# A change to a kernel

A Trainium2 kernel in Tile. Each change is traced through the code before it is run; then its result is given, and at the end why.

## The inputs

From the reference program:

~~~python
D_MODEL = 1024
BATCH = 1
SEQ = 1024
DEPTH = 1
CHUNK = 64
LEFT_CHUNKS = 8
BAND = (LEFT_CHUNKS + 1) * CHUNK
ATT_HEADS = 8
ATT_HEAD_DIM = 64
ATT_WIDTH = ATT_HEADS * ATT_HEAD_DIM
MAX_REL_DIST = 128
SGU_CHUNK = 128
SGU_GROUPS = 4
SGU_WIDTH = 512
SGU_GROUP_DIM = SGU_WIDTH // SGU_GROUPS
N_BRANCHES = 2
IN_WIDTH = 3 * ATT_WIDTH + 2 * SGU_WIDTH + N_BRANCHES * D_MODEL
D_FF = -(-(8 * D_MODEL) // (3 * 256)) * 256
EPS = 1e-6
_first_inputs = first_inputs
_narrow_inputs = first_inputs
D_PLE = 256
M_HEADS = 4
M_HEAD_DIM = 128
M_WIDTH = M_HEADS * M_HEAD_DIM
M_CONV = 5
M_CHUNK = 64
N_GATE = 4 * M_HEADS
A_HEADS = 8
A_KV_HEADS = 2
A_HEAD_DIM = 64
A_WIDTH = A_HEADS * A_HEAD_DIM
A_KV_WIDTH = A_KV_HEADS * A_HEAD_DIM
A_GROUP = A_HEADS // A_KV_HEADS
WINDOW = 128
A_BLOCK = 128
MIX_WIDTH = M_WIDTH + A_WIDTH
IN_WIDTH_2 = 4 * M_WIDTH + N_GATE + A_WIDTH + 2 * A_KV_WIDTH
D_FF_2 = ((-(-8 * D_MODEL // 3) + 255) // 256) * 256
ALPHA = (2 * DEPTH) ** 0.25
KW = 16
def setup_inputs(seed=0):
    out = dict(first_inputs(seed))
    for name, value in second_inputs(seed + 1).items():
        if name != "x":
            out[name + "_2"] = value
    for name, value in third_inputs(seed + 2).items():
        if name != "x":
            out[name + "_3"] = value
    return out
def setup_inputs(seed=0):
    import zlib
    import numpy as np
    out = dict(_drawn_inputs(seed))
    spreads = {}
    factors = {'conv_b_2': 35.832}
    for name, (base, spread) in spreads.items():
        noise = np.random.default_rng([zlib.crc32(name.encode()), seed]).standard_normal(out[name].shape)
        drawn = base * np.exp(spread * noise) if base else spread * noise
        out[name] = __import__('jax').numpy.asarray(drawn.astype(out[name].dtype))
    for name, factor in factors.items():
        out[name] = (out[name] * factor).astype(out[name].dtype)
    return out
~~~

## The kernel

This version passes the check below. Parts that the changes do not touch are left out, as marked.

~~~python
import math
from contextlib import ExitStack
import numpy as np
import concourse.bass as bass
import concourse.tile as tile
from concourse import mybir
from concourse._compat import with_exitstack
F32 = mybir.dt.float32
F32R = mybir.dt.float32r
AF = mybir.ActivationFunctionType
ALU = mybir.AluOpType
AX = mybir.AxisListType
PSUM = bass.MemoryType.PSUM
DRAM = bass.MemoryType.DRAM
P = 128
S = 1024
D = 1024
NT = S // P
KD = D // P
HS = S // 2
F_TILES = 2816 // P
LAST = 4
BIG = 1e30
EPS = 1e-6
@with_exitstack
def kernel_body(ctx: ExitStack, tc: tile.TileContext, a, out, blocks=(1, 2, 3)):
    nc = tc.nc
    mm = nc.tensor.matmul
# ... lines 29 to 32 left out
    def pool(name, bufs=1, space=None, side=None, c=ctx):
        kw = {} if space is None else {"space": space}
        if side:
            kw["side"] = side
        if space is not DRAM:
            kw["reuse_waits"] = "tile"
        return c.enter_context(tc.tile_pool(name=name, bufs=bufs, **kw))
    def f(ap):
        return ap.bitcast(F32)
    def row_bcast(src, n, off=0):
        return bass.AP(tensor=src.tensor, offset=src.offset + off, ap=[[0, P], [1, n]])
# ... lines 44 to 47 left out
    sq_c = const.tile([P, 4, P], F32, name="sq_c")
    nc.scalar.dma_start(sq_c, a["squares"])
    ident = sq_c[:, 0]
    mhalf = const.tile([P, 1], F32, name="mhalf")
    nc.vector.memset(mhalf, -0.5)
    eps_c = const.tile([P, 1], F32, name="eps_c")
    nc.vector.memset(eps_c, EPS)
    cols = const.tile([P, a["cols"].shape[1]], F32, name="cols")
    nc.scalar.dma_start(cols, a["cols"])
    COL = a["col_at"]
    half = const.tile([P, COL["halved"]], F32, name="half")
    nc.vector.tensor_scalar(out=half, in0=cols[:, 0:COL["halved"]], scalar1=0.5, scalar2=None, op0=ALU.mult)
    def col(name, i, src=None):
        o = COL[name] + i
        return (cols if src is None else src)[:, o:o + 1]
    def weight(src, pl=wp, bufs=4):
        raw = wp.tile([P, 1024], F32, name="w_raw", tag="w_raw", bufs=2)
        nc.sync.dma_start(raw, src)
        hi = pl.tile([P, 1024], F32R, name="w_hi", tag="w_hi", bufs=bufs)
        lo = pl.tile([P, 1024], F32R, name="w_lo", tag="w_lo", bufs=bufs)
        nc.vector.tensor_copy(hi, raw)
        nc.gpsimd.tensor_tensor(out=lo, in0=raw, in1=f(hi), op=ALU.subtract)
        return hi, lo
    def mm3(out_, terms, start=True, stop=True):
        n = len(terms)
        for i, ((lh, ll), (rh, rl)) in enumerate(terms):
            mm(out_, lh, rh, start=start and i == 0, stop=False)
            mm(out_, lh, rl, start=False, stop=False)
            mm(out_, ll, rh, start=False, stop=stop and i == n - 1)
    lane, turn = ["any"], [0]
    def mmtile(tag=None, bufs=2, shape=(P, 512)):
        if tag is None:
            tag = lane[0]
            if tag == "any":
                turn[0] += 1
                tag = ("mm", "mf", "mm")[turn[0] % 3]
            bufs = {"mm": 2, "mf": 1, "co": 3}[tag]
            if tag == "co":
                return pl_s[0].tile(list(shape), F32, name=tag, tag=tag, bufs=bufs)
        return ps.tile(list(shape), F32, name=tag, tag=tag, bufs=bufs)
    class on:
        def __init__(self, name):
            self.name = name
        def __enter__(self):
            self.old, lane[0] = lane[0], self.name
        def __exit__(self, *_):
            lane[0] = self.old
    def kslice(w, k, n=P):
        return tuple(t[:, k * n:(k + 1) * n] for t in w)
    def xslice(x, k, c0, c1):
        return tuple(t[:, k, c0:c1] for t in x)
    def fm(w, xh, nk=KD, k0=0, pt=None, start=True, stop=True):
        pt = mmtile() if pt is None else pt
        mm3(pt, [(kslice(w, k0 + k), xslice(xh, k, 0, HS)) for k in range(nk)], start, stop)
        return pt
    def split(hi, lo, src, scale=1.0, bias=None, eng=nc.vector):
        if bias is None:
            act(out=hi, in_=src, func=AF.Copy, scale=scale)
            if scale == 1.0:
                eng.tensor_tensor(out=lo, in0=src, in1=f(hi), op=ALU.subtract)
            else:
                stt(out=lo, in0=src, scalar=scale, in1=f(hi), op0=ALU.mult, op1=ALU.subtract)
        else:
            act(out=hi, in_=src, func=AF.Identity, bias=bias)
            stt(out=lo, in0=src, scalar=bias, in1=f(hi), op0=ALU.add, op1=ALU.subtract)
    def rstd_of(pl, ssum, n, eps, tag="rstd"):
        r = pl.tile([P, 1], F32, name=tag, tag=tag, bufs=4)
        ts(out=r, in0=ssum, scalar1=1.0 / n, scalar2=eps, op0=ALU.mult, op1=ALU.add)
        nc.gpsimd.tensor_tensor(out=r, in0=r, in1=mhalf, op=ALU.pow)
        return r
    def to_fm(xn, x_fm, t, nk=KD):
        hi, lo = x_fm[t // 4]
        c0 = (t % 4) * P
        for g in range(0, nk, 4):
            pt = mmtile("tr", 2)
            for j in range(4):
                nc.tensor.transpose(pt[:, j * P:(j + 1) * P], xn[:, (g + j) * P:(g + j + 1) * P], ident)
            pv = pt.rearrange("p (a b) -> p a b", a=4)
            split(hi[:, g:g + 4, c0:c0 + P], lo[:, g:g + 4, c0:c0 + P], pv)
    def rms_rows(pl, xt, gain, dst, tag="junk"):
        junk = pl.tile([P, D], F32, name="junk", tag=tag, bufs=1)
        ssum = pl.tile([P, 1], F32, name="ssum", tag="ssum", bufs=4)
        act(out=junk, in_=xt, func=AF.Square, accum_out=ssum)
        r = rstd_of(pl, ssum, D, EPS)
        stt(out=dst, in0=xt, scalar=r, in1=gain, op0=ALU.mult, op1=ALU.mult)
    class Staged:
        def __init__(self, *stages):
            self.stages, self.at, self.items = stages, 0, []
        def __call__(self, *item):
            if item:
                self.items.append(item)
            for k in range(len(self.stages) - 1, -1, -1):
                if 0 <= self.at - k < len(self.items):
                    self.stages[k](*self.items[self.at - k])
            self.at += 1
        def flush(self):
            for _ in self.stages[1:]:
                self()
    class FM:
        def __init__(self, parts):
            self.at = [(p_, j) for p_ in parts for j in range(p_.shape[1])]
        def __getitem__(self, idx):
            p_, k, c = idx
            if isinstance(k, slice):
                part, j = self.at[k.start]
                return part[p_, j:j + k.stop - k.start, c]
            part, j = self.at[k]
            return part[p_, j, c]
    def four(t):
        return t.rearrange("p (k c) -> p k c", c=HS)
    def fm_half(unit, tag):
        return tuple(FM([four(unit(f"{tag}{j}{g}")) for g in range(2)]) for j in range(2))
    def units(pl, n, tag="unit"):
        def unit(name):
            return pl.tile([P, 2048], F32R, name=name, tag=tag, bufs=n)
        return unit
    def same(dst, src, hf):
        return dst[:, hf * HS:(hf + 1) * HS], src
    def to_grid(dst, src, hf):
        d = dst.rearrange("p (c r) -> p c r", r=16)[:, :, 8 * hf:8 * hf + 8]
        return d, src.rearrange("p (r c) -> p c r", r=8)
    def same_rev(dst, src, hf):
        return dst[:, (1 - hf) * HS:(2 - hf) * HS], src[:, ::-1]
    def to_grid_rev(dst, src, hf):
        d, s = to_grid(dst, src, 1 - hf)
        return d, s[:, ::-1, ::-1]
    def heads_q(dst, src, hf, bias=None, view=same, eng=nc.vector):
        for h in range(2):
            o = 64 * h
            hi, sv = view(dst[o:o + 64, h], src[o:o + 64], hf)
            lo, _ = view(dst[64 - o:128 - o, h], src[o:o + 64], hf)
            split(hi, lo, sv, bias=None if bias is None else bias[o:o + 64], eng=eng)
    def heads_k(dst, dlo, src, hf, bias=None, view=same, dup=False):
# ... lines 181 to 199 left out
    def heads_v(dst, vt, nb=NT):
        for g in range(0, nb, 4):
            pt = mmtile("tr", 2)
            for j in range(4):
                nc.tensor.transpose(pt[:, j * P:(j + 1) * P], vt[:, (g + j) * P:(g + j + 1) * P], ident)
            pv = pt.rearrange("p (b h d) -> p h b d", b=4, h=2)
            split(dst[:, :, g:g + 4, 0:64], dst[:, :, g:g + 4, 64:128], pv)
    def attend(*args, **kw):
        for _ in attend_steps(*args, **kw):
            pass
    def attend_steps(pl, qs, qh, ks, kl, vs, bias_of, blocks_of, dst_of, smax=640, sink=None,
               act_norm=False, deep=False, rev=False):
        extra = 1 if sink is not None else 0
        for u in range(NT // 2):
# ... lines 214 to 216 left out
            if not act_norm:
                pth, ptl = (pl.tile([P, nb, 2 * P], F32R, name=n, tag=n, bufs=1) for n in ("pth", "ptl"))
            else:
                pth, ptl = (wp.tile([P, nb, 2 * P], F32R, name=n, tag=n, bufs=4) for n in ("w_hi", "w_lo"))
            for z in range(2):
# ... lines 222 to 226 left out
                sp = pl_s[0].tile([P, np_, 512], F32, name="sp", tag="sp", bufs=(3 if deep else 2) if smax < 512 else 1)
# ... lines 228 to 234 left out
                st = pl.tile([P, smax + extra], F32, name="st", tag="st", bufs=3 if act_norm else 2)
                nmax = pl.tile([P, 1], F32, name="nmax", tag="nmax", bufs=4)
# ... lines 237 to 243 left out
                ssum = pl.tile([P, 1], F32, name="ssum", tag="ssum", bufs=4)
# ... lines 245 to 253 left out
                    pt = mmtile("tr", 2)
# ... lines 255 to 259 left out
            pv = mmtile("mm", 2)[:, :2 * P] if deep else pl_s[0].tile([P, 2 * P], F32, name="pv", tag="pv", bufs=1)
# ... lines 261 to 269 left out
            part = pl.tile([64, 2 * P], F32, name="part", tag="part", bufs=1)
# ... lines 271 to 278 left out
    def ffn(pl, x_fm, acc, w_in, w_out, before_last, done, group=2):
        pend = None
        def up(fi):
            at = tuple(pl.tile([P, S], F32R, name=f"act_{j}", tag=f"act_{j}", bufs=4) for j in ("hi", "lo"))
            wg, wu = weight(w_in[fi]), weight(w_in[F_TILES + fi])
            for hf in range(2):
                g = fm(wg, x_fm[hf])
                u = fm(wu, x_fm[hf])
                sg = pl.tile([P, HS], F32, name="sg", tag="sg", bufs=1)
# ... lines 288 to 292 left out
            return at
        def down(fis, ats, done=None):
            ws = [weight(w_out[fi]) for fi in fis]
            for t in range(NT):
                for n in range(2):
                    pt = mmtile()
                    mm3(pt, [(tuple(x[:, t * P:(t + 1) * P] for x in at), kslice(w, n, 512))
                             for at, w in zip(ats, ws)])
                    h = acc[t][:, n * 512:(n + 1) * 512]
                    tt(out=h, in0=h, in1=pt, op=ALU.add)
                if done:
                    done(t)
# ... lines 305 to 316 left out
    def tm(x_fm, t, ws, c0=0, n=512, nk=2, width=512, pt=None, start=True, stop=True, k0=0):
        pt = mmtile() if pt is None else pt
        hi, lo = x_fm[t // 4]
        r = slice((t % 4) * P, (t % 4 + 1) * P)
        terms = []
        for j, w in enumerate(ws):
            for k in range(nk):
                kk = k0 + j * nk + k
                terms.append(((hi[:, kk, r], lo[:, kk, r]),
                              tuple(x[:, k * width + c0:k * width + c0 + n] for x in w)))
        mm3(pt[:, :n], terms, start, stop)
        return pt
    def block1(x_src, begin, finish):
# ... lines 330 to 332 left out
        def new_fm(tag):
            return [fm_half(unit, f"{tag}{hf}") for hf in range(2)]
# ... lines 335 to 337 left out
        attT = rp.tile([P, 4, S], F32, name="attT")
        with ExitStack() as c:
            np1 = pool("norm1", c=c)
            gain = np1.tile([P, D], F32, name="gain")
            for t in range(NT):
                xt = np1.tile([P, D], F32, name="xt", tag="xt", bufs=4)
# ... lines 344 to 346 left out
                xn = np1.tile([P, D], F32, name="xn", tag="xn", bufs=2)
                rms_rows(np1, xt, gain, xn)
                to_fm(xn, x_fm, t)
        gates_d = dram.tile([16, P, S], F32, name="gates_d")
        with ExitStack() as c:
# ... lines 352 to 354 left out
            for hp in range(4):
# ... lines 356 to 359 left out
                kl = ap_.tile([P, S], F32R, name="kl", tag="kl", bufs=2)
                vt = ap_.tile([P, S], F32, name="vt", tag="vt", bufs=1)
# ... lines 362 to 368 left out
                for h in range(2):
                    hd = 2 * hp + h
                    bias = ap_.tile([P, 640], F32, name="bias", tag="bias", bufs=2)
# ... lines 372 to 376 left out
                    def dst_of(u, src, hp=hp, h=h):
                        return attT[64 * h:64 * h + 64, hp, u * 256:(u + 1) * 256], src
# ... lines 379 to 381 left out
                for ci in ((0, 1, 2), (3, 4, 5, 6), (7, 8, 9, 10), (11, 12, 13, 14, 15))[hp]:
                    wg = weight(a["w_in"][16 + ci])
                    for hf in range(2):
                        with on("mf"):
                            pt = fm(wg, x_fm[hf])
                        go = ap_.tile([P, HS], F32, name="go", tag="go", bufs=2)
# ... lines 388 to 391 left out
        with ExitStack() as c:
            sp_ = pool("sgu", c=c)
            bs_b = sp_.tile([P, 512], F32, name="bs_b")
            nc.scalar.dma_start(bs_b, row_bcast(a["sgu_b"], 512))
            lg = sp_.tile([P, 512], F32, name="lg")
            nc.scalar.dma_start(lg, row_bcast(a["sgu_norm_gain"], 512))
            lb = sp_.tile([P, 512], F32, name="lb")
            nc.scalar.dma_start(lb, row_bcast(a["sgu_norm_bias"], 512))
            wsT = sp_.tile([P, 4, P], F32, name="wsT")
# ... lines 401 to 404 left out
            vln = sp_.tile([P, NT, 512], F32, name="vln")
            uT = sp_.tile([P, 4, S], F32, name="uT")
# ... lines 407 to 416 left out
            for g in range(4):
                for hf in range(2):
# ... lines 419 to 422 left out
                    mx = sp_.tile([P, 4, P], F32, name="mx", tag="mx", bufs=2)
# ... lines 424 to 429 left out
        with ExitStack() as c:
            bp = pool("br", c=c)
            att_u = [tuple(bp.tile([P, 4, HS], F32R, name=f"att{hf}{j}") for j in range(2)) for hf in range(2)]
# ... lines 433 to 437 left out
            for ci in range(8):
                w = weight(a["w_br"][ci])
                for hf in range(2):
                    gs = []
                    for b in range(2):
                        g = bp.tile([P, HS], F32, name="gt", tag="gt", bufs=4)
# ... lines 444 to 454 left out
        h = [hp_.tile([P, D], F32, name=f"h{t}") for t in range(NT)]
        h_fm = new_fm("h1")
        with ExitStack() as c:
            np1 = pool("norm2", c=c)
            gain = np1.tile([P, D], F32, name="gain")
# ... lines 460 to 463 left out
            def norm(t):
                xns[t] = np1.tile([P, D], F32, name="xn", tag="xn", bufs=2)
                rms_rows(np1, h[t], gain, xns[t])
# ... lines 467 to 477 left out
        def before_last():
            mo.close()
            nxt.append(begin())
            np1 = pool("norm3", c=mp)
            gain = np1.tile([P, D], F32, name="gain")
            nc.scalar.dma_start(gain, row_bcast(a["norm_final"], D))
            nxt.append((np1, gain))
        done = Staged(lambda t: rms_rows(*(nxt[1][0], h[t], nxt[1][1], h[t])),
                      *(lambda t, fn=fn: fn(t, h[t], nxt[0], nxt[1][0]) for fn in finish))
        with ExitStack() as c:
            fp = pool("ffn1", side="right", c=c)
            ffn(fp, h_fm, h, a["w_ffn_in"], a["w_ffn_out"], before_last, done)
        mp.close()
        return nxt[0]
    def layer_norm(pl, src, dst, n, eps, g, b):
        nch = (n + 511) // 512
        st = pl.tile([P, nch, 6], F32, name="bn_st", tag="bn_st", bufs=3)
        for i in range(nch):
            nc.vector.bn_stats(out=st[:, i], in_=src[:, i * 512:(i + 1) * 512])
        mv = pl.tile([P, 2], F32, name="bn_mv", tag="bn_mv", bufs=4)
        nc.vector.bn_aggr(out=mv, in_=st)
        r = rstd_of(pl, mv[:, 1:2], 1, eps, "lrstd")
        ts(out=dst, in0=src, scalar1=mv[:, 0:1], scalar2=r, op0=ALU.subtract, op1=ALU.mult)
        if g is not None:
            tt(out=dst, in0=dst, in1=g, op=ALU.mult)
            (nc.gpsimd if n == D else nc.vector).tensor_tensor(out=dst, in0=dst, in1=b, op=ALU.add)
    ALPHA = 2.0 ** 0.25
    x2_d = dram.tile([S, D], F32, name="x2_d")
    def begin2():
        st = ExitStack()
        unit = units(pool("m2", c=st), 8)
        return st, [fm_half(unit, f"x2{hf}") for hf in range(2)]
    def finish1(t, ht, nxt, pl):
        nc.sync.dma_start(x2_d[t * P:(t + 1) * P], ht)
        to_fm(ht, nxt[1], t)
    mix_d = dram.tile([4, P, S], F32, name="mix_d")
    pj_d = [dram.tile([P, S], F32, name=f"pj_d{j}") for j in range(6)]
    pp_d = dram.tile([2, NT, P, HS], F32, name="pp_d")
    rows_d = dram.tile([2, 8, S], F32, name="rows_d")
    dec_d = dram.tile([8, 8], F32, name="dec_d")
    late = []
    def flush():
        while late:
            nc.sync.dma_start(*late.pop(0))
    def gqa(unit, unitb, h):
        with ExitStack() as c:
            gp = pool("gqa", c=c)
            pl_s[0] = pool("s2", space=PSUM, c=c)
            far = gp.tile([P, 384], F32, name="far")
            nc.scalar.dma_start(far, a["far"])
            sink = gp.tile([P, 8], F32, name="sink")
            nc.scalar.dma_start(sink, row_bcast(a["attn_sink_2"], 8))
            ts(out=sink, in0=sink, scalar1=-1.0, scalar2=None, op0=ALU.mult)
            def staged(src):
                r = wp.tile([P, S], F32, name="w_raw", tag="w_raw", bufs=2)
                nc.sync.dma_start(r, src)
                return r
            def halves(x):
                return [x[:, hf * HS:(hf + 1) * HS] for hf in range(2)]
# ... lines 537 to 542 left out
            def load_q(hp):
                qs = two(gp.tile([P, 2048], F32R, name="qs", tag="qs", bufs=1) if hp % 2 else unitb("qs"))
                for hf, v in enumerate(halves(staged(pj_d[2 + hp]))):
                    heads_q(qs, v, hf, eng=nc.gpsimd if hp else nc.vector)
                return qs
            qs = load_q(0)
            flush()
            mixa, mixb = ([tuple(four(unit(f"mix{i}{hf}{j}")) for j in range(2)) for hf in range(2)] for i in range(2))
            load_fm(mixa, mix_d, 4, nc.gpsimd)
            for t in range(NT):
                nc.sync.dma_start(h[t], x2_d[t * P:(t + 1) * P])
            for hp in range(4):
                aT = gp.tile([P, S], F32, name="aT", tag="aT", bufs=2)
                for hh in range(2):
                    hd = 2 * hp + hh
                    kv = hd // 4
                    bias = gp.tile([P, 384], F32, name="bias", tag="bias", bufs=2)
                    nc.gpsimd.tensor_scalar(out=bias, in0=far, scalar1=-(2.0 ** (2 - hd)), scalar2=None, op0=ALU.mult)
                    def bias_of(t):
                        return bias[:, (P if t == 0 else 0):(256 if t == NT - 1 else 384)]
                    def dst_of(u, src, aT=aT, hh=hh):
                        return aT[64 * hh:64 * hh + 64, u * 256:(u + 1) * 256], src
# ... lines 565 to 573 left out
                if hp < 2:
                    n = hp
                    ws = [weight(a["w_out_2"][n, j]) for j in range(2)]
                    for t in range(NT):
                        with on("mf"):
                            pt = tm(mixa, t, ws)
                        hs_ = h[t][:, n * 512:(n + 1) * 512]
                        stt(out=hs_, in0=hs_, scalar=ALPHA, in1=pt, op0=ALU.mult, op1=ALU.add)
        return mixb
    def ple_proj(pl):
        p = [weight(a["p_2"][k]) for k in range(2)]
        for n in range(2):
            w = weight(a["w_ple_proj_2"][n, 0])
            for t in range(NT):
                pt = mmtile()
                mm3(pt, [(kslice(x, t), kslice(w, k, 512)) for k, x in enumerate(p)])
                o = pl.tile([P, HS], F32, name="pj", tag="pj", bufs=2)
                act(out=o, in_=pt, func=AF.Copy)
                nc.scalar.dma_start(pp_d[n, t], o)
    def mlstm(x_fm):
        rs = ExitStack()
        lc = pool("mcols", side="right", c=rs)
        acols = lc.tile([P, NT, 2, 4], F32, name="acols")
        wacols = lc.tile([P, NT, 2, 4], F32, name="wacols")
        emcols = lc.tile([P, NT, 2, 4], F32, name="emcols")
        dec = lc.tile([P, 2, 4, NT], F32, name="dec")
        KS = 128.0 ** -0.5
        with ExitStack() as c:
            rp = pool("rows", c=c)
            def row(name):
                return rp.tile([64, S], F32, name=name)
# ... lines 605 to 620 left out
            def scan(o, d0, d1, op0, op1):
                sc = nc.vector.tensor_tensor_scan
                sc(out=o[0:4], data0=d0[0:4], data1=d1[0:4], initial=0.0, op0=op0, op1=op1)
                r = slice(None, None, -1)
                sc(out=o[32:36, r], data0=d0[32:36, r], data1=d1[32:36, r], initial=0.0, op0=op0, op1=op1)
# ... lines 626 to 631 left out
            mp_ = rp.tile([64, NT], F32, name="mp_")
            ml = rp.tile([64, NT], F32, name="ml")
# ... lines 634 to 639 left out
            def to_cols(dst, src):
                pt = mmtile("tr", 2)
                for ci in range(NT):
                    nc.tensor.transpose(pt[:, ci * 64:(ci + 1) * 64], src[:, ci * P:(ci + 1) * P], ident[0:64, 0:64])
                nc.vector.tensor_copy(dst, pt.rearrange("p (c d r) -> p c d r", c=NT, d=2)[:, :, :, 0:4])
            def bc(x):
                return x.unsqueeze(2).to_broadcast([64, NT, P])
# ... lines 647 to 668 left out
        for tag, n, bufs in (("xp", S + 4, 2), ("qk", S, 3), ("th", S, 1), ("kw0", S, 1), ("kw1", S, 1)):
            lp.tile([P, n], F32, name=tag, tag=tag, bufs=bufs)
        vt = lp.tile([P, NT, 4, V1], F32, name="vt")
        nc.gpsimd.memset(vt[:, :, :, P:V1], 1.0)
        wv = [weight(a["w_v_2"][j]) for j in range(4)]
        for t in range(NT):
            pt = tm(x_fm, t, wv)
            act(out=vt[:, t, :, 0:P], in_=pt.rearrange("p (h d) -> p h d", h=4), func=AF.Copy)
        lane[0] = "mm"
        for h in range(4):
            qk = []
            for j in (h, 4 + h):
                w = weight(a["w_in_2"][j])
                xp = lp.tile([P, S + 4], F32, name="xp", tag="xp", bufs=2)
# ... lines 683 to 686 left out
                y = lp.tile([P, S], F32, name="qk", tag="qk", bufs=3)
                th = lp.tile([P, S], F32, name="th", tag="th", bufs=1)
# ... lines 689 to 698 left out
            st = [lp.tile([P, NT, V1], F32, name=f"st{d}", tag=f"st{d}") for d in range(2)]
            W = [lp.tile([P, S], F32, name=f"W{d}", tag=f"W{d}") for d in range(2)]
            qw = [lp.tile([P, S], F32, name=f"qw{d}", tag=f"qw{d}") for d in range(2)]
            kw = [lp.tile([P, S], F32, name=f"kw{d}", tag=f"kw{d}") for d in range(2)]
            hm = lp.tile([P, NT, P], F32, name="hm", tag="hm", bufs=1)
# ... lines 704 to 714 left out
            for g in range(2):
                pt = mmtile("tr", 2)
                for j in range(4):
                    ci = 4 * g + j
                    nc.tensor.transpose(pt[:, j * P:(j + 1) * P], k[:, ci * P:(ci + 1) * P], ident)
                p3 = pt.rearrange("p (c t) -> p c t", t=P)
                for d in range(2):
                    tt(out=kw3[d][:, 4 * g:4 * g + 4], in0=p3,
                       in1=wacols[:, 4 * g:4 * g + 4, d, h].unsqueeze(2).to_broadcast([P, 4, P]), op=ALU.mult)
            for d in range(2):
                order = list(range(NT)) if d == 0 else list(range(NT - 1, -1, -1))
                prev = None
                for i, ci in enumerate(order[:-1]):
                    nx = order[i + 1]
                    pt = mmtile()
                    mm(pt[:, :V1], kw3[d][:, ci], vt[:, ci, h], start=True, stop=True)
                    if i == 0:
                        nc.vector.tensor_copy(st[d][:, nx], pt[:, :V1])
                    else:
                        stt(out=st[d][:, nx], in0=st[d][:, ci], scalar=dec[:, d, h, ci:ci + 1], in1=pt[:, :V1],
                            op0=ALU.mult, op1=ALU.add)
            for g in range(2):
                pt = mmtile()
                for j in range(4):
                    sl = slice((4 * g + j) * P, (4 * g + j + 1) * P)
                    mm(pt[:, j * P:(j + 1) * P], k[:, sl], q[:, sl], start=True, stop=True)
                for d in range(2):
                    w = W[d][:, g * 512:(g + 1) * 512]
                    stt(out=w, in0=pt, scalar=0.25 * KS, in1=w, op0=ALU.mult, op1=ALU.mult)
            for d in range(2):
                zero = 0 if d == 0 else NT - 1
                for c0 in range(0, NT, 3):
                    n = min(3, NT - c0)
                    pt = mmtile()
                    p3 = pt[:, :480].rearrange("p (c e) -> p c e", c=3)
                    for j in range(n):
                        ci = c0 + j
                        mm(p3[:, j, :V1], W3[d][:, ci], vt[:, ci, h], start=True, stop=ci == zero)
                        if ci != zero:
                            mm(p3[:, j, :V1], qw[d][:, ci * P:(ci + 1) * P], st[d][:, ci], start=False, stop=True)
                    dn = lp.tile([P, 3], F32, name="dn", tag="dn", bufs=4)
                    act(out=dn[:, :n], in_=p3[:, :n, P], func=AF.Abs)
                    tt(out=dn[:, :n], in0=dn[:, :n], in1=emcols[:, c0:c0 + n, d, h], op=ALU.max)
                    nc.vector.reciprocal(out=dn[:, :n], in_=dn[:, :n])
                    rb = dn[:, :n].unsqueeze(2).to_broadcast([P, n, P])
                    if d == 0:
                        tt(out=hm[:, c0:c0 + n], in0=p3[:, :n, 0:P], in1=rb, op=ALU.mult)
                    else:
                        h2 = lp.tile([P, 3, P], F32, name="h2", tag="h2", bufs=1)
                        tt(out=h2[:, :n], in0=p3[:, :n, 0:P], in1=rb, op=ALU.mult)
                        nc.gpsimd.tensor_tensor(out=hm[:, c0:c0 + n], in0=hm[:, c0:c0 + n], in1=h2[:, :n], op=ALU.add)
            wo = weight(a["w_in_2"][14 + h])
            so = lp.tile([P, S], F32, name="so", tag="so", bufs=2)
            lane[0] = "mf"
            for hf in range(2):
                act(out=so[:, hf * HS:(hf + 1) * HS], in_=fm(wo, x_fm[hf]), func=AF.Tanh, scale=0.5)
            ts(out=so, in0=so, scalar1=1.0, scalar2=0.5, op0=ALU.add, op1=ALU.mult)
            lane[0] = "mm"
            mv = lp.tile([P, NT, 2], F32, name="mv", tag="mv")
            rs_ = lp.tile([P, NT], F32, name="rs_", tag="rs_")
            for ci in range(NT):
                bs = lp.tile([P, 6], F32, name="bs", tag="bs", bufs=2)
# ... lines 777 to 783 left out
            hT = lp.tile([P, S], F32, name="hT", tag="hT", bufs=2)
            for g in range(2):
                pt = mmtile("tr", 2)
                for j in range(4):
                    nc.tensor.transpose(pt[:, j * P:(j + 1) * P], hm[:, 4 * g + j], ident)
                sl = slice(g * HS, (g + 1) * HS)
                stt(out=hT[:, sl], in0=pt, scalar=col("mlstm_norm_g_2", h), in1=so[:, sl], op0=ALU.mult, op1=ALU.mult)
            late.append((mix_d[h], hT))
            lane[0] = "mf"
            for j in ((0, 1), (2,), (3,), (4, 5))[h]:
                w = weight(a["w_in_2"][(12, 13, 8, 9, 10, 11)[j]])
                for hf in range(2):
                    pj = lp.tile([P, HS], F32, name="pj", tag="pj", bufs=2)
                    act(out=pj, in_=fm(w, x_fm[hf]), func=AF.Copy)
                    nc.scalar.dma_start(pj_d[j][:, hf * HS:(hf + 1) * HS], pj)
            lane[0] = "mm"
        with on("mf"):
            ple_proj(lp)
        lane[0] = "any"
        rs.close()
    def load_fm(r, src, nk, eng=nc.vector):
        for k in range(nk):
            for hf in range(2):
                hi, lo = (x[:, k, 0:HS] for x in r[hf])
                nc.sync.dma_start(f(lo), src[k][:, hf * HS:(hf + 1) * HS])
                act(out=hi, in_=f(lo), func=AF.Copy)
                eng.tensor_tensor(out=lo, in0=f(lo), in1=f(hi), op=ALU.subtract)
    def block2(x2, begin, finish):
# ... lines 812 to 819 left out
        h = [hp_.tile([P, D], F32, name=f"h{t}") for t in range(NT)]
        mix = gqa(unit, unitb, h)
        x_fm = [fm_half(u, "y2") for u in (unitb, unit)]
        with ExitStack() as c:
            np_ = pool("ln1", c=c)
            g, b = (np_.tile([P, D], F32, name=n) for n in ("lng", "lnb"))
            nc.scalar.dma_start(g, row_bcast(a["ln1_g_2"], D))
            nc.scalar.dma_start(b, row_bcast(a["ln1_b_2"], D))
            wss = [[weight(a["w_out_2"][n, j]) for j in range(2, 4)] for n in range(2)]
            def rows(t):
                for n, ws in enumerate(wss):
                    pt = tm(mix, t, ws)
                    hh = h[t][:, n * 512:(n + 1) * 512]
                    tt(out=hh, in0=hh, in1=pt, op=ALU.add)
            def cols_of(t):
                to_fm(h[t], x_fm, t)
                act(out=h[t], in_=h[t], func=AF.Copy, scale=ALPHA)
            st = Staged(rows, lambda t: layer_norm(np_, h[t], h[t], D, 1e-5, g, b), cols_of)
            for t in range(NT):
                st(t)
            st.flush()
        nxt = []
        def before_last():
            mo.close()
            nxt.append(begin())
            np_ = pool("ln2", c=hs)
            g, b = (np_.tile([P, D], F32, name=n) for n in ("lng", "lnb"))
            nc.scalar.dma_start(g, row_bcast(a["ln2_g_2"], D))
            nc.scalar.dma_start(b, row_bcast(a["ln2_b_2"], D))
            nxt.append((np_, g, b))
        with ExitStack() as c:
            pp = pool("ple", c=c)
            for n in range(2):
                ws = [weight(a["w_ple_gate_2"][n, j]) for j in range(4)]
                for t in range(NT):
                    pb = pp.tile([P, HS], F32, name="pb", tag="pb", bufs=4)
                    nc.sync.dma_start(pb, pp_d[n, t])
                    pa = tm(x_fm, t, ws)
                    sg = pp.tile([P, HS], F32, name="sg", tag="sg", bufs=2)
# ... lines 859 to 861 left out
                    nc.gpsimd.tensor_tensor(out=hh, in0=hh, in1=sg, op=ALU.add)
        done = Staged(lambda t: layer_norm(nxt[1][0], h[t], h[t], D, 1e-5, *nxt[1][1:]),
                      *(lambda t, fn=fn: fn(t, h[t], nxt[0], nxt[1][0]) for fn in finish))
        with ExitStack() as c:
            fp = pool("ffn2", side="right", c=c)
            ffn(fp, x_fm, h, a["w_ffn_in_2"], a["w_ffn_out_2"], before_last, done)
        hs.close()
        return nxt[0]
    x3_d = dram.tile([S, D], F32, name="x3_d")
    y_d = dram.tile([KD, P, S], F32, name="y_d")
    z_d = dram.tile([KD, P, S], F32, name="z_d")
    cv_d = dram.tile([4, P, S], F32, name="cv_d")
    rpb_d = dram.tile([8, 16, 31 * 16], F32, name="rpb_d")
    g3, xn3 = [None], {}
    def begin3():
        st = ExitStack()
        unit = units(pool("m4", c=st), 8)
        return st, [fm_half(unit, f"x3{hf}") for hf in range(2)]
    def finish2(t, ht, nxt, pl):
        if t == 0:
            g3[0] = pl.tile([P, D], F32, name="g3")
            nc.scalar.dma_start(g3[0], row_bcast(a["ln_g_3"], D))
        nc.sync.dma_start(x3_d[t * P:(t + 1) * P], ht)
        xn3[t] = pl.tile([P, D], F32, name="xn", tag="xn", bufs=3)
        rms_rows(pl, ht, g3[0], xn3[t])
    def finish2_fm(t, ht, nxt, pl):
        to_fm(xn3.pop(t), nxt[1], t)
    def group_norm_gate(pl, items, tag="sq"):
        rs, zs = [], []
        for v, hf, k, gain, dst in items:
            sq = pl.tile([P, HS], F32, name="sq", tag=tag, bufs=1)
            act(out=sq, in_=v, func=AF.Square)
            pt = mmtile()
            mm(pt, sq_c[:, 1], sq, start=True, stop=True)
            z = pl.tile([P, HS], F32, name="z", tag="z", bufs=2)
            nc.scalar.dma_start(z, z_d[k, :, hf * HS:(hf + 1) * HS])
            r = pl.tile([P, HS], F32, name="gr", tag="gr", bufs=2)
            nc.vector.tensor_copy(r, pt)
            rs.append(r)
            zs.append(z)
        for r in rs:
            act(out=r, in_=r, func=AF.Ln, scale=1.0 / 64, bias=eps_c)
        for r in rs:
            act(out=r, in_=r, func=AF.Exp, scale=-0.5)
        for z in zs:
            th = pl.tile([P, HS], F32, name="sq", tag=tag, bufs=1)
            act(out=th, in_=z, func=AF.Tanh, scale=0.5)
            stt(out=z, in0=th, scalar=1.0, in1=z, op0=ALU.add, op1=ALU.mult)
        for (v, hf, k, gain, dst), r, z in zip(items, rs, zs):
            stt(out=r, in0=v, scalar=gain, in1=r, op0=ALU.mult, op1=ALU.mult)
            if dst is None:
                nc.gpsimd.tensor_tensor(out=r, in0=r, in1=z, op=ALU.mult)
                nc.sync.dma_start(y_d[k, :, hf * HS:(hf + 1) * HS], r)
            else:
                tt(out=r, in0=r, in1=z, op=ALU.mult)
                split(dst[0], dst[1], r)
    def block3(x3, begin, finish):
        x_st, x_fm = x3
        w3 = a["w_in_3"]
        TAP, PAD = 31, 15
        POOL_TAPS = 10
# ... lines 923 to 926 left out
        nas, us = ExitStack(), ExitStack()
        np_ = pool("na", side="right", c=nas)
        pl_s[0] = pool("s3", space=PSUM, c=nas)
        mask = np_.tile([P, 768], F32, name="mask")
        nc.scalar.dma_start(mask, a["na_mask"])
        cp = pool("conv", side="right", c=us)
        def glu(i):
            wb, wa = weight(w3[4 + i]), weight(w3[i])
            u = cp.tile([P, S + 2 * PAD], F32, name="u", tag="u", bufs=2)
            nc.gpsimd.memset(u[:, 0:PAD], 0.0)
            nc.gpsimd.memset(u[:, S + PAD:], 0.0)
            for hf in range(2):
                sg = cp.tile([P, HS], F32, name="sg", tag="sg", bufs=1)
                act(out=sg, in_=fm(wb, x_fm[hf]), func=AF.Tanh, scale=0.5, bias=col("b_in_3", 4 + i, half))
                ts(out=sg, in0=sg, scalar1=1.0, scalar2=0.5, op0=ALU.add, op1=ALU.mult)
                stt(out=u[:, PAD + hf * HS:PAD + (hf + 1) * HS], in0=fm(wa, x_fm[hf]), scalar=col("b_in_3", i), in1=sg,
                    op0=ALU.add, op1=ALU.mult)
                yield 1
            return u
        def dwconv(i, u):
            y = cp.tile([P, S], F32, name="cy", tag="cy", bufs=2)
            y2 = cp.tile([P, S], F32, name="y2", tag="y2")
            for k in range(TAP):
                w = col("dw_w_3", 4 * k + i)
                src = u[:, k:k + S]
                if k == 0:
                    ts(out=y, in0=src, scalar1=w, scalar2=col("dw_b_3", i), op0=ALU.mult, op1=ALU.add)
                elif k < TAP - POOL_TAPS:
                    stt(out=y, in0=src, scalar=w, in1=y, op0=ALU.mult, op1=ALU.add)
                elif k == TAP - POOL_TAPS:
                    act(out=y2, in_=src, func=AF.Copy, scale=w)
                else:
                    pr = cp.tile([P, S], F32, name="pr", tag="pr", bufs=1)
                    act(out=pr, in_=src, func=AF.Copy, scale=w)
                    nc.gpsimd.tensor_tensor(out=y2, in0=y2, in1=pr, op=ALU.add)
            tt(out=y, in0=y, in1=y2, op=ALU.add)
            nc.sync.dma_start(cv_d[i], y)
        def conv_branch(cp2, hf):
            n_fm = tuple(cp2.tile([P, 4, HS], F32R, name=f"cn{j}", tag=f"cn{j}") for j in range(2))
            for t in range(4):
                cv = cp2.tile([P, 4, P], F32, name="cv", tag="cv", bufs=2)
                c0 = (4 * hf + t) * P
                nc.scalar.dma_start(cv, cv_d[:, :, c0:c0 + P].rearrange("i p c -> p i c"))
                pt = mmtile("tr", 2)
                for i in range(4):
                    nc.tensor.transpose(pt[:, i * P:(i + 1) * P], cv[:, i], ident)
                xn = cp2.tile([P, 512], F32, name="xn", tag="xn", bufs=2)
                layer_norm(cp2, pt, xn, 512, EPS, None, None)
                pt = mmtile("tr", 2)
                for i in range(4):
                    nc.tensor.transpose(pt[:, i * P:(i + 1) * P], xn[:, i * P:(i + 1) * P], ident)
                sl = cp2.tile([P, 4, P], F32, name="sl", tag="sl", bufs=1)
                for i in range(4):
                    act(out=sl[:, i], in_=pt[:, i * P:(i + 1) * P], func=AF.Identity, scale=col("cln_g_3", i),
                        bias=col("cln_b_3", i))
                sl = sl.rearrange("p i c -> p (i c)")
                act(out=xn, in_=sl, func=AF.Tanh, scale=0.5)
                stt(out=sl, in0=xn, scalar=1.0, in1=sl, op0=ALU.add, op1=ALU.mult)
                hi, lo = (x[:, :, t * P:(t + 1) * P] for x in n_fm)
                split(hi, lo, sl.rearrange("p (i c) -> p i c", i=4), scale=0.5)
                yield 1
            for i in range(0, 4, 2):
                wpw = weight(a["pw_w"][i // 2])
                items = []
                for j in range(2):
                    pv = fm(wpw, n_fm, nk=4, k0=4 * j)
                    v = cp2.tile([P, HS], F32, name="v", tag=("cv", "xn")[i // 2], bufs=2)
                    act(out=v, in_=pv, func=AF.Identity, bias=col("pw_b_3", i + j))
                    items.append((v, hf, i + j, col("gn_conv_g_3", i + j, half), None))
                    yield 1
                group_norm_gate(cp2, items, "sl")
        def zgate(pl, i):
            j = 8 + i if i < 4 else 20 + i
            wz = weight(w3[j])
            for hf in range(2):
                zr = pl.tile([P, HS], F32, name="zr", tag="zr", bufs=2)
                act(out=zr, in_=fm(wz, x_fm[hf]), func=AF.Identity, bias=col("b_in_3", j))
                nc.sync.dma_start(z_d[i, :, hf * HS:(hf + 1) * HS], zr)
                yield 1
        pend = []
        def na_pair(hp):
            wq, wk, wv = (weight(w3[j * 4 + hp]) for j in (3, 4, 5))
            qs = np_.tile([P, 2, S], F32R, name="qs", tag="qs", bufs=1)
            ks = np_.tile([P, 2, S], F32R, name="ks", tag="ks", bufs=1)
            kl = np_.tile([P, S], F32R, name="kl", tag="kl", bufs=1)
            vs = np_.tile([P, 2, NT, P], F32R, name="vs", tag="vs", bufs=1)
            vt = np_.tile([P, S], F32, name="vt", tag="vt", bufs=1)
            for hf in range(2):
                heads_q(qs, fm(wq, x_fm[hf]), hf, col("b_in_3", 12 + hp), to_grid_rev)
            for hf in range(2):
                heads_k(ks, kl, fm(wk, x_fm[hf]), hf, col("b_in_3", 16 + hp), to_grid)
            if pend:
                na_gate(*pend.pop(), None)
            for hf in range(2):
                d, sv = to_grid(vt, fm(wv, x_fm[hf]), hf)
                act(out=d, in_=sv, func=AF.Identity, bias=col("b_in_3", 20 + hp))
            heads_v(vs, vt)
            yield "in"
            aT = np_.tile([P, S], F32, name="aT", tag="vt", bufs=1)
            for h in range(2):
                hd = 2 * hp + h
                hk = np_.tile([P, 384], F32, name="hk", tag="hk", bufs=1)
                nc.scalar.dma_start(hk, bass.AP(tensor=rpb_d.tensor, offset=rpb_d.offset + hd * 16 * 496,
                                                ap=[[16, 8], [496, 16], [1, 384]]))
                bias = np_.tile([P, 768], F32, name="bias", tag="bias", bufs=1)
                for j in range(2):
                    sl = slice(384 * j, 384 * (j + 1))
                    stt(out=bias[:, sl], in0=hk, scalar=8.0, in1=mask[:, sl], op0=ALU.mult, op1=ALU.add)
                def bias_of(t):
                    o = 0 if t in (0, NT - 1) else 384
                    return bias[:, o + (P if t == 0 else 0):o + (256 if t == NT - 1 else 384)]
                def dst_of(u, src, aT=aT, h=h):
                    o = aT[64 * h:64 * h + 64].rearrange("p (r c) -> p c r", c=64)[:, 16 * u:16 * u + 16]
                    return o, src.rearrange("p (c r) -> p c r", r=16)
                yield from attend_steps(np_, qs[:, h], qs[64 * h:64 * h + 64, h], ks[:, h], kl[64 * h:64 * h + 64], vs[:, h],
                                        bias_of, lambda t: (max(0, t - 1), min(NT, t + 2)), dst_of, smax=384, rev=True)
            pend.append((hp, aT))
        def na_gate(hp, aT, last):
            group_norm_gate(np_, [(aT[:, hf * HS:(hf + 1) * HS], hf, 4 + hp, col("gn_att_g_3", hp, half),
                                   [x[:, 0] for x in last[hf]] if last else None) for hf in range(2)])
        def weave(main, fills, n=8, bank="mf"):
            m, done, left = sum(c for _, c in fills), 0, [g for g, _ in fills]
            for i, _ in enumerate(main):
                while left and done * n < (i + 1) * m:
                    with on(bank):
                        if next(left[0], None) is None:
                            left.pop(0)
                        else:
                            done += 1
            for g in left:
                with on(bank):
                    for _ in g:
                        pass
        def conv_in(i):
            u = yield from glu(i)
            dwconv(i, u)
        lane[0] = "mm"
        for i in range(2):
            weave((), [(conv_in(i), 2)])
        p0 = na_pair(0)
        next(p0)
        weave(p0, [(conv_in(2), 2), (conv_in(3), 2), (zgate(np_, 4), 2), (zgate(np_, 0), 2)])
        us.close()
        with ExitStack() as c:
            cp2 = pool("conv2", side="right", c=c)
            p1 = na_pair(1)
            next(p1)
            weave(p1, [(zgate(np_, i), 2) for i in (5, 1, 2, 3)] + [(conv_branch(cp2, 0), 8)])
            p2 = na_pair(2)
            next(p2)
            weave(p2, [(zgate(np_, 6), 2), (zgate(np_, 7), 2), (conv_branch(cp2, 1), 8)])
            p3 = na_pair(3)
            next(p3)
        x_st.close()
        with ExitStack() as c:
            yp = pool("y3", c=c)
            unit = units(yp, 4)
            sev = [yp.tile([P, 3, HS], F32R, name="y3", tag="y3", bufs=4) for _ in range(4)]
            last = [[yp.tile([P, 1, HS], F32R, name="y7", tag="y7", bufs=4) for j in range(2)] for hf in range(2)]
            y_fm = [tuple(FM([four(unit("y3a")), sev[2 * hf + j], last[hf][j]]) for j in range(2)) for hf in range(2)]
            load_fm(y_fm, y_d, KD - 1)
            h = [yp.tile([P, D], F32, name=f"h{t}") for t in range(NT)]
            for t in range(NT):
                nc.scalar.dma_start(h[t], x3_d[t * P:(t + 1) * P])
            def w_out(t, n, ws, **kw):
                hh = h[t][:, n * 512:(n + 1) * 512]
                tt(out=hh, in0=hh, in1=tm(y_fm, t, ws, **kw), op=ALU.add)
            def known():
                for n in range(2):
                    ws = [weight(a["w_out_3"][n, j]) for j in range(3)]
                    for t in range(NT):
                        w_out(t, n, ws)
                        yield 1
            weave(p3, [(known(), 16)], bank="any")
            lane[0] = "any"
            na_gate(*pend.pop(), last)
            g = np_.tile([P, D], F32, name="fg", tag="qs", bufs=1)
            nc.scalar.dma_start(g, row_bcast(a["final_g_3"], D))
            ws = [weight(a["w_out_3"][n, 3]) for n in range(2)]
            for t in range(NT):
                for n in range(2):
                    w_out(t, n, ws[n:n + 1], k0=6)
                rms_rows(np_, h[t], g, h[t], "ks")
                finish[0](t, h[t])
        nas.close()
    def to_out(t, ht, *_):
        nc.sync.dma_start(out[t * P:(t + 1) * P], ht)
    def start(nxt, finish):
        with tc.tile_pool(name="xin", bufs=2) as pl:
            for t in range(NT):
                xt = pl.tile([P, D], F32, name="xt")
                nc.sync.dma_start(xt, a["x"][t * P:(t + 1) * P])
                for fn in finish:
                    fn(t, xt, nxt, pl)
        return nxt
# ... lines 1122 to 1124 left out
    for b, body in ((1, block1), (2, block2), (3, block3)):
        if b not in blocks:
            continue
        n = b + 1 if b + 1 in blocks else 4
        if nxt is None:
            nxt = a["x"] if b == 1 else start(begin[b](), finish[b])
        nxt = body(nxt, begin[n], finish[n])
def _fm(w):
    k, n = w.shape
    return w.reshape(k // P, P, n // P, P).transpose(2, 1, 0, 3).reshape(n // P, P, k)
def _tm(w):
    k, n = w.shape
    return w.reshape(k // 256, 2, P, n // 512, 512).transpose(3, 0, 2, 1, 4).reshape(n // 512, k // 256, P, 1024)
def _colv(v):
    return v.reshape(-1, P).T
def _layout(i, x=None):
# ... lines 1141 to 1181 left out
    cs = [(n, _colv(g(n)[0].reshape(-1))) for n in ("b_gate", "b_in_3", "gn_conv_g_3", "gn_att_g_3")]
    halved = sum(c.shape[1] for _, c in cs)
    cs += [("bg_2", bg), ("conv_w_2", _colv(g("conv_w_2")[0].reshape(-1))), ("conv_b_2", _colv(g("conv_b_2")[0])),
          ("mlstm_norm_g_2", _colv(g("mlstm_norm_g_2")[0]))]
# ... lines 1186 to 1207 left out
_NAMES = ["squares", "cols", "x", "norm_mix", "w_in", "w_vs", "rel", "sgu_norm_gain", "sgu_norm_bias", "sgu_wT", "sgu_b",
# ... lines 1209 to 1212 left out
def kernel(**inputs):
# ... lines 1214 to 1216 left out
    data, at = _layout(inputs)
    nc = _bacc.Bacc("TRN2", target_bir_lowering=False, num_devices=1)
    arrays, args = {}, {"col_at": at}
    for name in _NAMES:
        v = data[name]
        arrays[f"in_{name}_dram"] = v
        args[name] = nc.dram_tensor(f"in_{name}_dram", v.shape, mybir.dt.from_np(v.dtype), kind="ExternalInput").ap()
    out = nc.dram_tensor("out_0_dram", (S, D), F32, kind="ExternalOutput").ap()
    with _tile.TileContext(nc, schedule_with_timeline_sim=True) as tc:
        kernel_body(tc, args, out)
    r = _run(nc, [arrays], core_ids=[0])
    return r.results[0]["out_0_dram"].reshape(1, S, D)
~~~

## The check

Each version is built for the chip and then run in the instruction-level simulator with its race detector on. The run must end, and the outputs must be finite and agree with the reference within bounds. A version can fail by a data race, a semaphore race, a deadlock, NaN or inf, wrong values, a read of memory that it has not written, or a refusal by the build. The simulator fills memory that was never written with NaN and refuses most reads of bytes that still belong to an earlier tile. Tile gives a tile its slot at its first write; tiles of one tag take their slots in the order in which the code first writes them, while other ready work may be reordered; a deadlock over slots is found when the kernel is built.

## Change 1, to the kernel above

~~~diff
--- before.py
+++ after.py
@@ -961,18 +961,18 @@
                     nc.gpsimd.tensor_tensor(out=y2, in0=y2, in1=pr, op=ALU.add)
             tt(out=y, in0=y, in1=y2, op=ALU.add)
             nc.sync.dma_start(cv_d[i], y)
-        def conv_branch(cp2, hf):
-            n_fm = tuple(cp2.tile([P, 4, HS], F32R, name=f"cn{j}", tag=f"cn{j}") for j in range(2))
+        def conv_ln(cp2, n_fm, hf):
+            n_fm.extend(cp2.tile([P, 4, HS], F32R, name=f"cn{j}", tag=f"cn{j}") for j in range(2))
             for t in range(4):
                 cv = cp2.tile([P, 4, P], F32, name="cv", tag="cv", bufs=2)
                 c0 = (4 * hf + t) * P
                 nc.scalar.dma_start(cv, cv_d[:, :, c0:c0 + P].rearrange("i p c -> p i c"))
-                pt = mmtile("tr", 2)
+                pt = mmtile()
                 for i in range(4):
                     nc.tensor.transpose(pt[:, i * P:(i + 1) * P], cv[:, i], ident)
                 xn = cp2.tile([P, 512], F32, name="xn", tag="xn", bufs=2)
                 layer_norm(cp2, pt, xn, 512, EPS, None, None)
-                pt = mmtile("tr", 2)
+                pt = mmtile()
                 for i in range(4):
                     nc.tensor.transpose(pt[:, i * P:(i + 1) * P], xn[:, i * P:(i + 1) * P], ident)
                 sl = cp2.tile([P, 4, P], F32, name="sl", tag="sl", bufs=1)
@@ -985,6 +985,7 @@
                 hi, lo = (x[:, :, t * P:(t + 1) * P] for x in n_fm)
                 split(hi, lo, sl.rearrange("p (i c) -> p i c", i=4), scale=0.5)
                 yield 1
+        def conv_pw(cp2, n_fm, hf):
             for i in range(0, 4, 2):
                 wpw = weight(a["pw_w"][i // 2])
                 items = []
@@ -1044,37 +1045,41 @@
         def na_gate(hp, aT, last):
             group_norm_gate(np_, [(aT[:, hf * HS:(hf + 1) * HS], hf, 4 + hp, col("gn_att_g_3", hp, half),
                                    [x[:, 0] for x in last[hf]] if last else None) for hf in range(2)])
-        def weave(main, fills, n=8, bank="mf"):
-            m, done, left = sum(c for _, c in fills), 0, [g for g, _ in fills]
+        def weave(main, *streams, n=8):
+            left = [[bank, [g for g, _ in fills], 0, sum(c for _, c in fills)] for bank, fills in streams]
+            def steps(st, upto):
+                while st[1] and (upto is None or st[2] < upto):
+                    with on(st[0]):
+                        if next(st[1][0], None) is None:
+                            st[1].pop(0)
+                        else:
+                            st[2] += 1
             for i, _ in enumerate(main):
-                while left and done * n < (i + 1) * m:
-                    with on(bank):
-                        if next(left[0], None) is None:
-                            left.pop(0)
-                        else:
-                            done += 1
-            for g in left:
-                with on(bank):
-                    for _ in g:
-                        pass
+                for st in left:
+                    steps(st, st[3] * (i + 1) / n)
+            for st in left:
+                steps(st, None)
         def conv_in(i):
             u = yield from glu(i)
             dwconv(i, u)
         lane[0] = "mm"
         for i in range(2):
-            weave((), [(conv_in(i), 2)])
+            weave((), ("mf", [(conv_in(i), 2)]))
         p0 = na_pair(0)
         next(p0)
-        weave(p0, [(conv_in(2), 2), (conv_in(3), 2), (zgate(np_, 4), 2), (zgate(np_, 0), 2)])
+        weave(p0, ("mf", [(conv_in(2), 2), (conv_in(3), 2), (zgate(np_, 4), 2), (zgate(np_, 0), 2)]))
         us.close()
         with ExitStack() as c:
             cp2 = pool("conv2", side="right", c=c)
+            n_fm = [[], []]
             p1 = na_pair(1)
             next(p1)
-            weave(p1, [(zgate(np_, i), 2) for i in (5, 1, 2, 3)] + [(conv_branch(cp2, 0), 8)])
+            weave(p1, ("mm", [(zgate(np_, i), 2) for i in (5, 1, 2, 3)] + [(conv_pw(cp2, n_fm[0], 0), 4)]),
+                  ("mf", [(conv_ln(cp2, n_fm[0], 0), 4)]))
             p2 = na_pair(2)
             next(p2)
-            weave(p2, [(zgate(np_, 6), 2), (zgate(np_, 7), 2), (conv_branch(cp2, 1), 8)])
+            weave(p2, ("mm", [(zgate(np_, i), 2) for i in (6, 7)] + [(conv_pw(cp2, n_fm[1], 1), 4)]),
+                  ("mf", [(conv_ln(cp2, n_fm[1], 1), 4)]), n=8)
             p3 = na_pair(3)
             next(p3)
         x_st.close()
@@ -1097,7 +1102,7 @@
                     for t in range(NT):
                         w_out(t, n, ws)
                         yield 1
-            weave(p3, [(known(), 16)], bank="any")
+            weave(p3, ("any", [(known(), 16)]))
             lane[0] = "any"
             na_gate(*pend.pop(), last)
             g = np_.tile([P, D], F32, name="fg", tag="qs", bufs=1)
~~~

### Trace

1. The hunks in order.
 - `conv_branch` is split. `conv_ln(cp2, n_fm, hf)` allocates `cn0`/`cn1` ([P, 4, 512], F32R, one buffer each) into a caller's list and yields four times. Its two transpose targets move from PSUM tag "tr" (2 buffers) to `mmtile()`, the current lane.
 - `conv_pw(cp2, n_fm, hf)` holds the pointwise matmuls and gates, and yields four times.
 - `weave` now takes several streams, each with its own bank, generator list, done count and total.
 - The two `conv_in` calls, the p0 call and the p3 call are rewritten for the new signature.
 - p1 and p2 now run two streams: "mm" with `zgate`s and then `conv_pw`, and "mf" with `conv_ln`.

2. PSUM tags of `conv_ln`. Under `on("mf")`, `mmtile()` gives tag "mf" with bufs 1 and shape (P, 512). Per trip, the first `pt` is written by four transposes and read by `layer_norm` into `xn`. The second is written from `xn` and read by four activations. Does the second need the first's slot while the first is still live? The last reader of the first is the `ts(out=dst, in0=src, ...)` inside `layer_norm`, before the second is written. One buffer suffices. Each tile is 128 x 512 fp32 = 2048 bytes, one bank.

3. The names. `n_fm = [[], []]` is passed as `n_fm[0]`, and a generator body runs only at its first `next`. Could `conv_pw` meet an empty list? `fm(wpw, n_fm, nk=4, k0=4 * j)` evaluates `tuple(t[:, k, c0:c1] for t in x)` when called, and the unpack `((lh, ll), (rh, rl))` needs two entries. `conv_ln` extends the list at its first step, so the answer depends on the interleaving, run in step 5.

4. The single-stream calls. For p0 the stream total is 8 and the limit is 8 * (i + 1) / 8. The old condition `done * n < (i + 1) * m` is the same comparison divided by n. `steps(st, None)` drains the rest. For `weave((), ("mf", ...))` the main is empty, so everything drains. For p3 the total is 16 with lane "any". These calls keep their former order.

5. The p1 call by hand. Stream A ("mm"): four `zgate`s of two yields and `conv_pw` of four, total 12, so the limit at main step i is 12 * (i + 1) / 8 = 1.5 * (i + 1). Stream B ("mf"): total 4, limit 0.5 * (i + 1). At each i, `for st in left` runs A first and then B, and each runs while its count is below the limit.
 - i=0: A limit 1.5, count 2; B limit 0.5, count 1 (t=0 written).
 - i=1: A limit 3, count 3; B limit 1, count 1.
 - i=2: A limit 4.5, count 5; B limit 1.5, count 2 (t=1 written).
 - i=3: A limit 6, count 6; B limit 2, count 2.
 - i=4: A limit 7.5, count 8, all `zgate` yields used; B limit 2.5, count 3 (t=2 written).
 - i=5: A limit 9, count 8 < 9. The spent `zgate` returns None and is popped; `next(conv_pw)` then runs to its first yield. B still stands at 3.
 - i=6: A limit 10.5, count 11; then B limit 3.5, count 4 (t=3 written).
 So the list is not empty at i=5, which closes step 3, but `conv_pw` has started with one `conv_ln` trip outstanding.

6. What does that first `conv_pw` step read? `pv = fm(wpw, n_fm, nk=4, k0=4 * j)` goes through `xslice(xh, k, 0, HS)`, columns 0 to 511 of both `cn0` and `cn1` for k = 0..3. The writers are `hi, lo = (x[:, :, t * P:(t + 1) * P] for x in n_fm)` followed by `split(...)`. Trips t = 0, 1, 2 cover columns 0 to 383. Columns 384 to 511 are written only at t=3, emitted at i=6 after A's steps 10 and 11.
 Does Tile delay the read until that write? Its dependencies follow the emitted order of accesses. A read emitted before a write gives a write-after-read edge, so the t=3 write waits for the matmul. Nothing makes the matmul wait for a later write.

7. Does this depend on the yields of `attend_steps`, whose yield lines are left out? With six or more main yields, i=5 occurs as computed. With fewer, the loop ends with B at three or fewer, and the drain `for st in left: steps(st, None)` finishes A, `conv_pw` included, before B's fourth trip. Every count gives the early read.

8. What lies in those bytes? `cn0` and `cn1` are first allocated in the pool "conv2", opened on the right side after `us.close()` released the pool "conv". Each is 4 x 512 x 4 = 8192 bytes per partition. For each k, 512 bytes of the row were not written by the new tile. They either still belong to an earlier tile, such as `u`, `cy` or `y2`, or were never written and hold NaN. Both are reads of bytes this tile has not written.

9. The p2 call. Stream A: two `zgate`s and `conv_pw`, total 8, limit i + 1. Stream B limit 0.5 * (i + 1). `conv_pw` starts at i=4 (limit 5), when B has run up to i=3 with limit 2, so two trips. Columns 256 to 511 are unwritten then, with `n_fm[1]` in the slots of the first `cn` tiles. The same fault, wider.

10. Other places. `v` shares tag "cv" or "xn" with `conv_ln`'s tiles, now interleaved. In p1 the order on "xn" becomes the `v` of i=2 j=0, then `xn` of t=3, then the `v` of j=1, on two buffers. The middle tile is released by its own last activation and `stt`, so a free slot exists if slots come from a free pool. That is not needed for the verdict. On "cv", both `v` tiles are read by the gate at A's step 11, before `cv` of t=3 is written.

11. Weighing. The read of columns 384 to 511 of `cn0`/`cn1` ahead of their writer is fixed by emission order, so it holds on every schedule, and it comes first in p1. NaN further on or wrong values would only be consequences. The forecast is a read of memory that was not written or still holds another tile's data.

Verdict before the run: it reads memory that it has not written, or goes out of bounds (chance of passing: 3 in 100).

### Result

The version read memory that it had not written, or went out of bounds.

~~~text
RuntimeError: Attempt to read data for sbuf tensor cn0_22220 (id: 2305) accessed memory that's potentially conflicting with
  - lng_19912 (line 846, id: 2013)
~~~

## Trying a fix

Steps 5, 6 and 9 found it: `cn0_22220` is read before its fourth trip. The stale bytes belong to `lng_19912`, made at line 846 in "ln2", not step 8's candidates. Both calls must finish `conv_ln` before `conv_pw`; pacing it first keeps the two lanes.

~~~diff
--- before.py
+++ after.py
@@ -1075,10 +1075,10 @@
             p1 = na_pair(1)
             next(p1)
-            weave(p1, ("mm", [(zgate(np_, i), 2) for i in (5, 1, 2, 3)] + [(conv_pw(cp2, n_fm[0], 0), 4)]),
-                  ("mf", [(conv_ln(cp2, n_fm[0], 0), 4)]))
+            weave(p1, ("mf", [(conv_ln(cp2, n_fm[0], 0), 8)]),
+                  ("mm", [(zgate(np_, i), 2) for i in (5, 1, 2, 3)] + [(conv_pw(cp2, n_fm[0], 0), 4)]))
             p2 = na_pair(2)
             next(p2)
-            weave(p2, ("mm", [(zgate(np_, i), 2) for i in (6, 7)] + [(conv_pw(cp2, n_fm[1], 1), 4)]),
-                  ("mf", [(conv_ln(cp2, n_fm[1], 1), 4)]), n=8)
+            weave(p2, ("mf", [(conv_ln(cp2, n_fm[1], 1), 8)]),
+                  ("mm", [(zgate(np_, i), 2) for i in (6, 7)] + [(conv_pw(cp2, n_fm[1], 1), 4)]), n=8)
             p3 = na_pair(3)
             next(p3)
~~~

With weight 8 the "mf" limit is i + 1, so all four trips are emitted by i=3. `conv_pw` starts at i=5 in p1 and i=4 in p2; an early drain also takes "mf" first. The shared tags "cv", "xn" and "sl" return to their former order, and no tile or buffer is added. The remaining risk is a slot deadlock or race from `zgate` now interleaving with `conv_ln`; separate PSUM tags make it small. Chance of passing: 88 in 100.

The patched version passed the check.

The run confirms that the two reordered calls pass together; neither call was tested alone, and the patched version was not run on a chip. The patch cures the fault: `conv_ln` is emitted whole before `conv_pw`. It gives up spreading the four trips out to i=6: they now fall one each at i=0 to i=3, and the weight 8 no longer counts yields. The order rests on the weights and stream order in the calls, since `weave` itself does not enforce it.

## Why change 1 failed

The deciding rule is that a read depends only on writes emitted before it, so most reads of bytes that the new tile has not yet written fail the check, this matmul's among them. It comes from the check's rule on memory and from the way Tile follows the emitted order. The old `conv_branch` was protected because its `for t in range(4)` loop ended before the pointwise loop began.

A chip would be harmed too: nothing makes the matmul wait for a write emitted after it, so stale bytes enter the product. Not run.

The trace in hindsight. The forecast was right. Step 5 decided it, with step 6.

Step 7 is false in "Every count gives the early read": with zero main yields the drain would run `conv_pw` on an empty list and fail at the unpack; from one yield up the claim holds. The yields of `attend_steps` are left out.

Step 8's candidates `u`, `cy` and `y2` were a guess that the run's message did not bear out.

Step 9's p2 fault (two trips at i=4) follows from the code, but the failing run stopped before it could show; the patched version lacks it. Step 10's doubt about tag "xn" does not arise in the patched version, which finishes `conv_ln` before those `v` tiles.

To carry over. When one generator is split into a producer and a consumer that a weaver paces separately, count both streams per main step and check that each read of the consumer is emitted after the producer's writes of the bytes it reads, in the final drain too. Here the consumer's first step reads the bytes of all four trips.
